# Expert weight streaming: a seven-slot ring for the two unrolled passes, with finer-grained final loads

A Trainium2 kernel in raw Bass, reviewed for correctness before it was run.

## The reference

~~~python
import math
import jax, jax.numpy as jnp
from jax import lax
import numpy as np
D_MODEL = 2048
BATCH = 1
SEQ = 256
DEPTH = 1
DEC_BATCH = 8
DEC_SEQ = 4
PAST_LEN = 2048
PAGE_SIZE = 128
N_HEADS = 16
HEAD_DIM = 64
ATTN_WIDTH = N_HEADS * HEAD_DIM
POOL_WIDTH = D_MODEL - ATTN_WIDTH
IN_WIDTH = 3 * ATTN_WIDTH + POOL_WIDTH
POOL_WINDOWS = (2, 4, 8, 16)
N_POOL_GROUPS = len(POOL_WINDOWS)
POOL_GROUP_WIDTH = POOL_WIDTH // N_POOL_GROUPS
POOL_BUF = max(POOL_WINDOWS) - 1
DILATED = ((128, 1), (512, 4), (2048, 16))
MAX_WINDOW = max(w for w, _ in DILATED)
QBLOCK = 128
NUM_BUCKETS = 32
MAX_DISTANCE = MAX_WINDOW
N_GROUPS = 4
EXPERTS_PER_GROUP = 4
N_EXPERTS = N_GROUPS * EXPERTS_PER_GROUP
TOP_K_INNER = 2
D_EXPERT = 512
EPS = 1e-6
SCALE = HEAD_DIM ** -0.5
NEG_INF = -1e30
kernel_name = 'hymba_pool_dilated_hmoe_step'
def _rms_norm(x, g):
    xf = x.astype(jnp.float32)
    y = xf * lax.rsqrt(jnp.mean(xf * xf, axis=-1, keepdims=True) + EPS)
    return (y * g.astype(jnp.float32)).astype(x.dtype)
def _rel_bucket(dist):
    max_exact = NUM_BUCKETS // 2
    df = jnp.maximum(dist, 1).astype(jnp.float32)
    large = max_exact + (jnp.log(df / max_exact) / math.log(MAX_DISTANCE / max_exact)
                         * (NUM_BUCKETS - max_exact)).astype(jnp.int32)
    large = jnp.minimum(large, NUM_BUCKETS - 1)
    return jnp.where(dist < max_exact, dist, large)
def _branch_bias(rel_bias, dilation, n_steps):
    j = jnp.arange(n_steps + 1, dtype=jnp.int32)
    return rel_bias[_rel_bucket(j * dilation)].astype(jnp.float32)
def _mixer_inputs(x, ln1_w, w_in, q_norm_w, k_norm_w):
    n, L, _ = x.shape
    z = _rms_norm(x, ln1_w) @ w_in
    q = z[..., :ATTN_WIDTH].reshape(n, L, N_HEADS, HEAD_DIM)
    k = z[..., ATTN_WIDTH:2 * ATTN_WIDTH].reshape(n, L, N_HEADS, HEAD_DIM)
    v = z[..., 2 * ATTN_WIDTH:3 * ATTN_WIDTH].reshape(n, L, N_HEADS, HEAD_DIM)
    u = z[..., 3 * ATTN_WIDTH:]
    return _rms_norm(q, q_norm_w), _rms_norm(k, k_norm_w), v, u
def _softmax_stats(scores, valid):
    s = jnp.where(valid, scores, NEG_INF)
    m = jnp.max(s, axis=-1, keepdims=True)
    p = jnp.exp(s - m)
    den = jnp.sum(p, axis=-1, keepdims=True)
    return p / den, m[..., 0] + jnp.log(den[..., 0])
def _dilated_prompt(q, k, v, bias_j, dilation, n_steps):
    b, s, h, hd = q.shape
    L = s // dilation
    n = b * dilation
    nb = -(-L // QBLOCK)
    lp = nb * QBLOCK
    def to_res(t):
        return t.reshape(b, L, dilation, h, hd).transpose(0, 2, 1, 3, 4).reshape(n, L, h, hd)
    qb = jnp.pad(to_res(q), ((0, 0), (0, lp - L), (0, 0), (0, 0))).reshape(n, nb, QBLOCK, h, hd)
    def key_windows(t):
        tp = jnp.pad(to_res(t), ((0, 0), (QBLOCK, lp - L), (0, 0), (0, 0)))
        tp = tp.reshape(n, nb + 1, QBLOCK, h, hd)
        return jnp.concatenate([tp[:, :-1], tp[:, 1:]], axis=2)
    kw, vw = key_windows(k), key_windows(v)
    qi = jnp.arange(QBLOCK)[:, None]
    kk = jnp.arange(2 * QBLOCK)[None, :]
    j = qi + QBLOCK - kk
    key_pos = jnp.arange(nb)[:, None, None] * QBLOCK - QBLOCK + kk[None]
    valid = ((j >= 0) & (j <= n_steps))[None] & (key_pos >= 0)
    bias = bias_j[jnp.clip(j, 0, n_steps)].transpose(2, 0, 1)
    scores = jnp.einsum('nbqhd,nbkhd->nbhqk', qb, kw,
                        preferred_element_type=jnp.float32) * SCALE + bias[None, None]
    p, lse = _softmax_stats(scores, valid[None, :, None])
    o = jnp.einsum('nbhqk,nbkhd->nbqhd', p, vw.astype(jnp.float32))
    lse = lse.transpose(0, 1, 3, 2)
    def from_res(t):
        t = t.reshape((n, lp) + t.shape[3:])[:, :L]
        t = t.reshape((b, dilation, L) + t.shape[2:]).swapaxes(1, 2)
        return t.reshape((b, s) + t.shape[3:])
    return from_res(o), from_res(lse)
def _dilated_sample(q, k_all, v_all, bias_j, dilation, n_steps, q_offset):
    T = q.shape[1]
    steps = jnp.arange(n_steps + 1)
    idx = (q_offset + jnp.arange(T))[:, None] - steps[None, :] * dilation
    valid = idx >= 0
    idx = jnp.maximum(idx, 0)
    kg = k_all[:, idx]
    vg = v_all[:, idx]
    scores = jnp.einsum('bthd,btjhd->bhtj', q, kg,
                        preferred_element_type=jnp.float32) * SCALE + bias_j.T[None, :, None, :]
    p, lse = _softmax_stats(scores, valid[None, None])
    o = jnp.einsum('bhtj,btjhd->bthd', p, vg.astype(jnp.float32))
    return o, lse.transpose(0, 2, 1)
def _merge_branches(results):
    o = jnp.stack([r[0] for r in results])
    lse = jnp.stack([r[1] for r in results])
    w = jax.nn.softmax(lse, axis=0)
    return jnp.sum(w[..., None] * o, axis=0)
def _pool_mix(u, prefix, start, w_pool, pool_scale):
    n, L, C = u.shape
    comb = jnp.concatenate([prefix.astype(u.dtype), u], axis=1)
    cs = jnp.cumsum(comb.astype(jnp.float32), axis=1)
    cs = jnp.concatenate([jnp.zeros((n, 1, C), jnp.float32), cs], axis=1)
    uf = u.astype(jnp.float32)
    pos = start + jnp.arange(L)
    parts = []
    for gi, w in enumerate(POOL_WINDOWS):
        sl = slice(gi * POOL_GROUP_WIDTH, (gi + 1) * POOL_GROUP_WIDTH)
        win_sum = cs[:, POOL_BUF + 1:POOL_BUF + 1 + L, sl] - cs[:, POOL_BUF + 1 - w:POOL_BUF + 1 - w + L, sl]
        cnt = jnp.minimum(pos + 1, w).astype(jnp.float32)[None, :, None]
        parts.append(win_sum / cnt - uf[..., sl])
    d = jnp.stack(parts, axis=2)
    y = jnp.einsum('nlgc,gce->nlge', d, w_pool.astype(jnp.float32)).reshape(n, L, C)
    y = y * pool_scale.astype(jnp.float32)
    return y.astype(u.dtype), comb[:, -POOL_BUF:]
def _hier_moe(h, w_rg, b_rg, w_re, b_re, w_gate, w_up, w_down):
    n, L, D = h.shape
    hf = h.reshape(n * L, D)
    lg = (hf @ w_rg).astype(jnp.float32) + b_rg.astype(jnp.float32)
    pg = jax.nn.softmax(lg, axis=-1)
    g_top = jnp.argmax(lg, axis=-1)
    p_top = jnp.take_along_axis(pg, g_top[:, None], axis=-1)[:, 0]
    le = ((hf @ w_re).astype(jnp.float32) + b_re.astype(jnp.float32)).reshape(-1, N_GROUPS, EXPERTS_PER_GROUP)
    le_g = jnp.take_along_axis(le, g_top[:, None, None], axis=1)[:, 0]
    top_v, top_i = lax.top_k(le_g, TOP_K_INNER)
    pe = jax.nn.softmax(top_v, axis=-1)
    eidx = g_top[:, None] * EXPERTS_PER_GROUP + top_i
    gates = jnp.sum(jax.nn.one_hot(eidx, N_EXPERTS, dtype=jnp.float32)
                    * (p_top[:, None] * pe)[..., None], axis=1)
    a = jnp.einsum('nd,edf->nef', hf, w_gate)
    b = jnp.einsum('nd,edf->nef', hf, w_up)
    hid = jax.nn.silu(a) * b * gates[..., None].astype(a.dtype)
    y = jnp.einsum('nef,efd->nd', hid, w_down)
    return y.reshape(n, L, D)
def _block_output(x, attn, pool, w_o, ln2_w, w_rg, b_rg, w_re, b_re, w_gate, w_up, w_down):
    n, L, _ = x.shape
    mix = jnp.concatenate([attn.reshape(n, L, ATTN_WIDTH).astype(x.dtype), pool.astype(x.dtype)], axis=-1)
    x = x + mix @ w_o
    return x + _hier_moe(_rms_norm(x, ln2_w), w_rg, b_rg, w_re, b_re, w_gate, w_up, w_down)
def setup_inputs(seed: int = 0) -> dict:
    key = jax.random.key(seed)
    ks = jax.random.split(key, 24)
    win_buf = min(MAX_WINDOW, PAST_LEN)
    nrm = jax.random.normal
    def w(k, shape, fan_in):
        return nrm(k, shape, jnp.float32) * fan_in ** -0.5
    return {
        'x_prompt': nrm(ks[0], (BATCH, SEQ, D_MODEL), jnp.float32),
        'x_sample': nrm(ks[1], (DEC_BATCH, DEC_SEQ, D_MODEL), jnp.float32),
        'cache_k': nrm(ks[2], (DEPTH, DEC_BATCH, win_buf, N_HEADS, HEAD_DIM), jnp.float32),
        'cache_v': nrm(ks[3], (DEPTH, DEC_BATCH, win_buf, N_HEADS, HEAD_DIM), jnp.float32),
        'state_pool': nrm(ks[4], (DEPTH, DEC_BATCH, POOL_BUF, POOL_WIDTH), jnp.float32),
        'rel_bias': 0.5 * nrm(ks[5], (NUM_BUCKETS, N_HEADS), jnp.float32),
        'ln1_w': 1.0 + 0.1 * nrm(ks[6], (DEPTH, D_MODEL), jnp.float32),
        'w_in': w(ks[7], (DEPTH, D_MODEL, IN_WIDTH), D_MODEL),
        'q_norm_w': 1.0 + 0.1 * nrm(ks[8], (DEPTH, HEAD_DIM), jnp.float32),
        'k_norm_w': 1.0 + 0.1 * nrm(ks[9], (DEPTH, HEAD_DIM), jnp.float32),
        'w_pool': w(ks[10], (DEPTH, N_POOL_GROUPS, POOL_GROUP_WIDTH, POOL_GROUP_WIDTH), POOL_GROUP_WIDTH),
        'pool_scale': 1.0 + 0.1 * nrm(ks[11], (DEPTH, POOL_WIDTH), jnp.float32),
        'w_o': w(ks[12], (DEPTH, D_MODEL, D_MODEL), D_MODEL),
        'ln2_w': 1.0 + 0.1 * nrm(ks[13], (DEPTH, D_MODEL), jnp.float32),
        'w_router_group': w(ks[14], (DEPTH, D_MODEL, N_GROUPS), D_MODEL),
        'b_router_group': 0.01 * nrm(ks[15], (DEPTH, N_GROUPS), jnp.float32),
        'w_router_expert': w(ks[16], (DEPTH, D_MODEL, N_EXPERTS), D_MODEL),
        'b_router_expert': 0.01 * nrm(ks[17], (DEPTH, N_EXPERTS), jnp.float32),
        'w_gate': w(ks[18], (DEPTH, N_EXPERTS, D_MODEL, D_EXPERT), D_MODEL),
        'w_up': w(ks[19], (DEPTH, N_EXPERTS, D_MODEL, D_EXPERT), D_MODEL),
        'w_down': w(ks[20], (DEPTH, N_EXPERTS, D_EXPERT, D_MODEL), D_EXPERT),
    }
def reference(x_prompt, x_sample, cache_k, cache_v, state_pool, rel_bias, ln1_w, w_in,
              q_norm_w, k_norm_w, w_pool, pool_scale, w_o, ln2_w, w_router_group,
              b_router_group, w_router_expert, b_router_expert, w_gate, w_up, w_down):
    biases = [_branch_bias(rel_bias, d, w // d) for (w, d) in DILATED]
    xp, xs = x_prompt, x_sample
    kp_l, vp_l, pp_l, ks_l, vs_l, ps_l = [], [], [], [], [], []
    for l in range(DEPTH):
        moe_w = (w_router_group[l], b_router_group[l], w_router_expert[l], b_router_expert[l],
                 w_gate[l], w_up[l], w_down[l])
        q, k, v, u = _mixer_inputs(xp, ln1_w[l], w_in[l], q_norm_w[l], k_norm_w[l])
        attn = _merge_branches([_dilated_prompt(q, k, v, bj, d, w // d)
                                for (w, d), bj in zip(DILATED, biases)])
        zeros_prefix = jnp.zeros((u.shape[0], POOL_BUF, u.shape[2]), u.dtype)
        pool, pbuf = _pool_mix(u, zeros_prefix, 0, w_pool[l], pool_scale[l])
        keep = min(MAX_WINDOW, xp.shape[1])
        kp_l.append(k[:, -keep:])
        vp_l.append(v[:, -keep:])
        pp_l.append(pbuf)
        xp = _block_output(xp, attn, pool, w_o[l], ln2_w[l], *moe_w)
        q, k, v, u = _mixer_inputs(xs, ln1_w[l], w_in[l], q_norm_w[l], k_norm_w[l])
        k_all = jnp.concatenate([cache_k[l].astype(k.dtype), k], axis=1)
        v_all = jnp.concatenate([cache_v[l].astype(v.dtype), v], axis=1)
        q_offset = cache_k.shape[2]
        attn = _merge_branches([_dilated_sample(q, k_all, v_all, bj, d, w // d, q_offset)
                                for (w, d), bj in zip(DILATED, biases)])
        pool, sbuf = _pool_mix(u, state_pool[l], PAST_LEN, w_pool[l], pool_scale[l])
        ks_l.append(k)
        vs_l.append(v)
        ps_l.append(sbuf)
        xs = _block_output(xs, attn, pool, w_o[l], ln2_w[l], *moe_w)
    return (xp, xs, jnp.stack(kp_l), jnp.stack(vp_l), jnp.stack(pp_l),
            jnp.stack(ks_l), jnp.stack(vs_l), jnp.stack(ps_l))
_drawn_inputs = setup_inputs
def setup_inputs(seed=0):
    import zlib
    import numpy as np
    out = dict(_drawn_inputs(seed))
    spreads = {}
    factors = {'q_norm_w': 2.925, 'b_router_group': 64.0, 'b_router_expert': 9.675}
    for name, (base, spread) in spreads.items():
        noise = np.random.default_rng([zlib.crc32(name.encode()), seed]).standard_normal(out[name].shape)
        drawn = base * np.exp(spread * noise) if base else spread * noise
        out[name] = __import__('jax').numpy.asarray(drawn.astype(out[name].dtype))
    for name, factor in factors.items():
        out[name] = (out[name] * factor).astype(out[name].dtype)
    return out
~~~

## The kernel before

This version passed the check below.

Parts that the change does not touch are left out, as marked.

~~~python
from contextlib import ExitStack
import math
import numpy as np
import concourse.bass as bass
from concourse import mybir
from concourse.alu_op_type import AluOpType as ALU
F32 = mybir.dt.float32
I32 = mybir.dt.int32
BF16 = mybir.dt.bfloat16
ACT = mybir.ActivationFunctionType
AX = mybir.AxisListType
P = 128
D = 2048
DC = D // P
SEQ, DEC_B, DEC_T, PAST = 256, 8, 4, 2048
NS = DEC_B * DEC_T
TOK = SEQ + NS
CHUNKS = [(0, 128), (128, 128), (256, 32)]
H, HD = 16, 64
PAIRS = H // 2
AW = H * HD
PW = D - AW
IN_W = 3 * AW + PW
TILE = 512
POOL_W = (2, 4, 8, 16)
BUF = 15
GW = PW // 4
NB = 32
EPS = 1e-6
SCALE = HD ** -0.5
NEG = -1e30
FE = 512
NG, EPG = 4, 4
NE = NG * EPG
SLOTS = 6
SLOT = 4096
NEAR = 128
SLOT3 = 3
NKEY = 11
KCOLS = NKEY * P
GV = 9
CAP = 64
RUN = 4
NQ = 24
PASSES = 3
# ... lines 46 to 57 left out
def shape_constants():
# ... lines 59 to 73 left out
    owner = np.tile(np.arange(NS) // 4, 4)
# ... lines 75 to 111 left out
class Steps:
# ... lines 113 to 118 left out
    def settle(self):
        self.eng.wait_ge(self.sem, self.n if self.turn is None else self.turn + self.n)
    def begin(self, turn, per):
        self.outer, self.per = self.n, per
# ... lines 123 to 130 left out
def build(nc, a, o, ctx):
    def sb(name, shape, dt=F32):
        return ctx.enter_context(nc.sbuf_tensor(name, shape, dt))
    def sem(name):
        return ctx.enter_context(nc.semaphore(name))
    ring = sb("ring", [P, SLOTS, SLOT])
    HT = sb("HT", [P, DC * TOK])
    X = sb("X", [P, 3 * D])
    Z = sb("Z", [P, 3 * IN_W])
# ... lines 140 to 147 left out
    PS = ctx.enter_context(nc.psum_tensor("PS", [P, 8, TILE], F32))
    KT, QK, zT = aux[:, 0:AW], aux[:, AW:AW + 768], aux[:, 3200:3200 + 2 * TOK]
    SF = aux[:, 1792:3200].rearrange("p (a n) -> p a n", n=P)
# ... lines 151 to 175 left out
    OS = X[:, 5120:5376]
    qT, kT = X[:, 5376:5632], X[:, 5632:5888]
    PP = Pf[:, 0:768].rearrange("p (b n) -> p b n", b=2)
    PPT = QK[:, :].rearrange("p (b n) -> p b n", b=2)
# ... lines 180 to 184 left out
    T = ring[:, 4, :].rearrange("p (h n) -> p h n", h=H)
# ... lines 186 to 190 left out
    R = X[:, 5264:5264 + 460]
    LG = X[0:20, 5728:5728 + TOK]
    R2 = X[:, 6016:6144]
    Pm = Z[:, 2048:3200].rearrange("p (c k n) -> p c k n", c=3, k=3)
    GT = gates[:, 0:(NQ + 2) * GV].rearrange("p (n v) -> p n v", v=GV)
    GS = [gates[:, (NQ + 2 + n) * GV:(NQ + 3 + n) * GV] for n in range(2)]
    XG = [X[:, n * D:(n + 1) * D] for n in range(2)]
    HTG = [v.rearrange("p (c t) -> p c t", t=4 * CAP) for v in (HT[:, 0:4096], Z[:, 4096:8192])]
    OUT = [Z[:, 8192 + 2048 * n:10240 + 2048 * n] for n in range(2)]
    SGT = [Z[:, 256 * n:256 * n + 256].rearrange("p (h t) -> p h t", t=P) for n in range(2)]
    SIL, HID = Z[:, 512:1024], Z[:, 1024:1536]
    HIDT = Z[:, 1536:2048].rearrange("p (f t) -> p f t", t=P)
    SR, SG = Z[:, 3200:3456], Z[:, 3456:3712]
    selb = [ranks[:, 2 * P + 12 + 16 * c:2 * P + 28 + 16 * c] for c in range(PASSES)]
    slot_no = route[:, 2 * P + 1:2 * P + 1 + CAP]
    g_scr = nc.dram_tensor("g_scr", (H, 384), F32).ap()
    q_scr = nc.dram_tensor("q_scr", (NS, AW), F32).ap()
    near_scr = nc.dram_tensor("near_scr", (P, 512), F32).ap()
    xT_scr = nc.dram_tensor("xT_scr", (P, DC * TOK), F32).ap()
    x1_scr = nc.dram_tensor("x1_scr", (TOK, D), F32).ap()
    landed = [sem(f"landed{s}") for s in range(SLOTS + 3)]
    x_in = [sem(f"x_in{k}") for k in range(3)]
    const_in, state_in, ln2_in = sem("const_in"), sem("state_in"), sem("ln2_in")
    one_in, keys_in, T_in, pool_in = (sem(n) for n in ("one_in", "keys_in", "T_in", "pool_in"))
    g_stored, route_in = sem("g_stored"), sem("route_in")
    x1_stored, x1_last = sem("x1_stored"), sem("x1_last")
    xT_kept, xT_stored, xT_in = sem("xT_kept"), sem("xT_stored"), [sem(f"xT_in{g}") for g in range(4)]
    stored, pstored = sem("stored"), sem("pstored")
    dve_step, act_step = sem("dve_step"), sem("act_step")
    squares, root_in, roots = sem("squares"), sem("root_in"), sem("roots")
    h_turned, h_moved = sem("h_turned"), sem("h_moved")
    rms_ready = sem("rms_ready")
# ... lines 223 to 230 left out
        sem(n) for n in ("kt_turned", "ktn", "near_done", "near_moved", "new_done", "new_moved"))
    scored, sm_in, sm_exp, sm_norm, sm_turned, ptn_moved, ptm_moved = (
        sem(n) for n in ("scored", "sm_in", "sm_exp", "sm_norm", "sm_turned", "ptn_moved", "ptm_moved"))
    v_in = [sem(f"v_in{n}") for n in range(2)]
    vn_in, o_zero, o_done, os_moved, sOT, ot_moved = (
        sem(n) for n in ("vn_in", "o_zero", "o_done", "os_moved", "sOT", "ot_moved"))
    d_done, d_moved, y_done, y_moved = (sem(n) for n in ("d_done", "d_moved", "y_done", "y_moved"))
    pT, qk_moved, pS, s_added, p_negmax, p_exp, p_inv, p_norm = (
        sem(n) for n in ("pT", "qk_moved", "pS", "s_added", "p_negmax", "p_exp", "p_inv", "p_norm"))
    pPT, ppt_moved, pO, po_moved = (sem(n) for n in ("pPT", "ppt_moved", "pO", "po_moved"))
    tables_in, down_part = sem("tables_in"), sem("down_part")
    wo_done, x1T_done, x1_turned, rows_moved = (sem(n) for n in ("wo_done", "x1T_done", "x1_turned", "rows_moved"))
    rl_done, rl_moved, lgT_done, expd = sem("rl_done"), sem("rl_moved"), sem("lgT_done"), sem("expd")
    exp_in, oh_ready, rank_done, pm_ready, idx_done, idx_ready, gates_ready = (
        sem(n) for n in ("exp_in", "oh_ready", "rank_done", "pm_ready", "idx_done", "idx_ready", "gates_ready"))
    idx_copied, pool_turn, rows_ready = sem("idx_copied"), sem("pool_turn"), sem("rows_ready")
    targets_ready = sem("targets_ready")
    gathered = [sem(f"gathered{n}") for n in range(2)]
    part_done, part_added, piece_in, half_out = (sem(n) for n in ("part_done", "part_added", "piece_in", "half_out"))
    scattered = [sem(f"scattered{n}") for n in range(2)]
    htg_turned, htg_moved, gs_ready = (sem(n) for n in ("htg_turned", "htg_moved", "gs_ready"))
    sr_ready, sgt_done, sgt_moved, sel_ready, erank_done, combined, out_moved = (
        sem(n) for n in ("sr_ready", "sgt_done", "sgt_moved", "sel_ready", "erank_done", "combined", "out_moved"))
    g0_used, u0_used, d0_used = sem("g0_used"), sem("u0_used"), sem("d0_used")
    gate_done, up_done, sil_ready, hid_ready = sem("gate_done"), sem("up_done"), sem("sil_ready"), sem("hid_ready")
    hidT_done, hidT_moved, down_done, out_rows = sem("hidT_done"), sem("hidT_moved"), sem("down_done"), sem("out_rows")
    w_in_t = a["w_in"][0].rearrange("(c p) n -> p c n", p=P)
    w_o_t = a["w_o"][0].rearrange("(c p) n -> p c n", p=P)
    xp_t = a["x_prompt"][0].rearrange("(c p) d -> p c d", p=P)
    xs_t = a["x_sample"].rearrange("b t d -> (b t) d")
    def load_columns(q, w_t, col, par):
        for half in range(2):
            s = 2 * par + half
            q.dma_start(ring[:, s, :].rearrange("p (c n) -> p c n", n=TILE),
                        w_t[:, half * 8:half * 8 + 8, col:col + TILE]).then_inc(landed[s], 16)
    def mid_rows(q, name, b, dst, done):
        q.dma_start(dst, a[name][0, b, PAST - 512:PAST - NEAR].rearrange("(s p) h d -> p s (h d)", p=P)).then_inc(done, 16)
    def far_rows(q, name, b, dst, done):
        src = a[name][0, b, 0:PAST - 512].rearrange("(s x j) h d -> x s j (h d)", j=16, x=32)
        for t in range(DEC_T):
            q.dma_start(dst[t:P:4, :, :], src[:, :, t, :]).then_inc(done, 16)
    def near_rows(q, name, b, dst, done):
        q.dma_start(dst, a[name][0, b, PAST - NEAR:PAST].rearrange("p h d -> p (h d)")).then_inc(done, 16)
    def k_landed(n):
        return sum(64 if m % 2 else 16 for m in range(n % 3, n + 1, 3))
    ORDER = (0, 2, 1)
    TURN_BANKS = (6, 7, 2, 3)
    LAST_BANKS = (2, 7, 0, 1)
    FIRST_BANKS = (7, 2, 5, 1)
    block = ctx.enter_context(nc.Block())
    BASE_WO = [4] * 4
    BASE_MOE = [n + 2 for n in BASE_WO] + [0] * 5
    slots = [ring[:, n, :] for n in range(SLOTS)] + [aux[:, :], Z[:, 4096:8192], Z[:, 8192:12288]]
    FIRST_SLOTS = (4, 5, 6, 0, 1, 2, 3, 7, 8, 4, 5, 0)
    LATER_SLOTS = (1, 2, 3, 4, 5, 0, 1, 2, 3, 4, 5, 0)
    QUARTERS = ((g0_used, 0), (gate_done, 0), (u0_used, 0), (up_done, 1), (d0_used, 1), (down_done, 1))
    def slot_of(first, it, k, j):
        if first and k == 0:
            n = FIRST_SLOTS[j]
            return n, 16 * (BASE_MOE[n] + 1 + j // 9)
        n = LATER_SLOTS[j]
        return n, it * 128 + 16 * (BASE_MOE[n] + 2 * k + (j + 3) // 6)
    @block.sync
    def _(sp):
        sp.dma_start(x_rows[:, 0, :], xp_t[:, 0, :]).then_inc(x_in[0], 16)
        sp.dma_start(x_rows[0:NS, 2, :], xs_t).then_inc(x_in[2], 16)
        sp.dma_start(x_rows[:, 1, :], xp_t[:, 1, :]).then_inc(x_in[1], 16)
        sp.dma_start(c_one, a["c_bias"]).then_inc(one_in, 16)
        for par in range(2):
            load_columns(sp, w_in_t, par * TILE, par)
        sp.dma_start(c_keys, a["c_keys"][:, 0:KCOLS]).then_inc(keys_in, 16)
        sp.dma_start(relB[32:41], a["c_keys"][32:41, KCOLS:KCOLS + P]).then_inc(keys_in, 16)
        sp.dma_start(relB[0:32].rearrange("p (b h) -> p b h", h=H),
                     a["small"][0:32, 572:588].unsqueeze(1).to_broadcast([32, DEC_B, H])).then_inc(keys_in, 16)
        def keys(n):
            (far_rows if n % 2 else mid_rows)(sp, "cache_k", n // 2, k_tile[n % 3], k_in[n % 3])
        def queries(b):
            for t in range(DEC_T):
                sp.dma_start(q_tile[b % 2][t:P:4, :],
                             q_scr[b * DEC_T + t:b * DEC_T + t + 1, :].to_broadcast([32, AW])).then_inc(q_in[b % 2], 16)
# ... lines 311 to 313 left out
        sp.wait_ge(h_turned, 12)
        sp.wait_ge(squares, 3)
        near_rows(sp, "cache_k", 0, near_k, near_in)
        keys(2)
# ... lines 318 to 320 left out
        for n in range(3, 2 * DEC_B):
            sp.wait_ge(k_used, n - 2)
            if n % 2 == 0 and n > 2:
                queries(n // 2)
            keys(n)
# ... lines 326 to 349 left out
        for b in range(2, DEC_B):
            sp.wait_ge(o_done, b - 1)
            values(b)
        sp.wait_ge(o_done, DEC_B - 1)
        load_columns(sp, w_o_t, 0, 0)
        sp.wait_ge(xT_stored, 16 * 4)
        sp.wait_ge(o_done, DEC_B)
        sp.wait_ge(y_done, 8)
        for g in range(4):
            c0, c1 = 4 * g * TOK, 4 * (g + 1) * TOK
            sp.dma_start(X[:, c0:c1], xT_scr[:, c0:c1]).then_inc(xT_in[g], 16)
        load_columns(sp, w_o_t, TILE, 1)
        sp.wait_ge(pO, PAIRS)
        sp.wait_ge(sOT, DEC_B)
        sp.wait_ge(y_done, 8)
        sp.dma_start(route, a["c_route"]).then_inc(route_in, 16)
        for par in range(2):
            sp.wait_ge(wo_done, 4 * par + 4)
            load_columns(sp, w_o_t, (2 + par) * TILE, par)
        sp.wait_ge(s_added, 2 * PAIRS)
        def experts(it, par8, first=False, last=False):
            def load(k, j, pieces=0):
                q, e = j // 2, j % 2
                name = ("w_gate", "w_up", "w_down")[q // 2]
                n, _ = slot_of(first, it, k, j)
                w = a[name][0, bass.ds(par8 * 8 + 2 * k + e, 1)]
                if q < 4:
                    dst = slots[n].rearrange("p (q n) -> p q n", n=RUN * TILE)
                    src = w.rearrange("a (q p c) n -> p (a q) (c n)", p=P, c=RUN)
                else:
                    dst = slots[n].rearrange("p (f n) -> p f n", n=D)
                    src = w.rearrange("a (f p) n -> p (a f) n", p=P)
                half = q % 2
                if not pieces:
                    sp.dma_start(dst, src[:, half * 2:half * 2 + 2, :]).then_inc(landed[n], 16)
                else:
                    r = pieces - 1
                    sp.dma_start(dst[:, r:r + 1, :], src[:, half * 2 + r:half * 2 + r + 1, :]
                                 ).then_inc(landed[n] if r else piece_in, 16)
            def quarter_done(k, q):
                done, ahead = QUARTERS[q]
                sp.wait_ge(done, it * 4 + (k + 1 + ahead))
            for k in range(4):
                for j in range(12):
                    if first and k == 0:
                        if j == 2:
                            sp.wait_ge(o_done, DEC_B)
                            sp.wait_ge(pO, PAIRS)
                        elif j == 3:
                            sp.wait_ge(wo_done, 12)
                        elif j == 5:
                            sp.wait_ge(wo_done, 16)
                        elif j == 7:
                            sp.wait_ge(x1_stored, 16 * 8)
                            sp.wait_ge(x1_last, 32)
                            sp.wait_ge(squares, 3 + 15)
                            sp.wait_ge(gathered[0], 16)
                        elif j in (9, 11):
                            quarter_done(0, j // 2 - 4)
                    elif first and k == 1 and j in (0, 1, 2):
                        if j != 1:
                            quarter_done(0, 2 + j // 2)
                    elif j % 2 == 0 or first and k == 1 and j == 3:
                        quarter_done(k - 1 if j < 6 else k, (j // 2 + 3) % 6)
                    if last and k == 3 and j in (6, 7):
                        for e in range(2):
                            load(k, 6 + e, j - 5)
                    else:
                        load(k, j)
        experts(0, 0, first=True)
        experts(1, 1, last=True)
        sp.wait_ge(idx_ready, 1)
        most = sp.value_load(pidx[0:1, 52:53], min_val=0, max_val=2 * TOK)
        with sp.If(most > P):
            with sp.Fori(1, 2 * PASSES) as c:
                with sp.Fori(0, 2) as j:
                    experts(c * 2 + j, j)
    @block.gpsimd
    def _(pool):
        for r in range(4):
            for q in range(DC // RUN):
                pool.dma_start(ln2R[32 * r:32 * r + 32, RUN * q:RUN * q + RUN].unsqueeze(2),
                               a["small"][:, 16 + 4 * q + r:17 + 4 * q + r].rearrange("(p c) n -> p c n", c=RUN),
                               allow_slow_non_contiguous=True).then_inc(ln2_in, 16)
        pool.dma_start(o["pool_sample"][0, :, 0:BUF - DEC_T, :], a["state_pool"][0, :, DEC_T:BUF, :]).then_inc(pstored, 16)
        pool.wait_ge(normed, 1)
        pool.dma_start(q_scr, z[0:NS, 2, 0:AW]).then_inc(q_stored, 16)
        for b in range(DEC_B):
            pool.wait_ge(near_moved, b + 1)
            for j in range(4):
                pool.dma_start(bass.AP(near_scr.tensor, (b * H + 2 * j) * 512, [[128, 8], [4096, 2], [1, 128]]),
                               near_s[b % 2][32 * j:32 * j + 8, :].rearrange("p (i n) -> p i n", i=2)
                               ).then_inc(near_out[b % 2], 16)
# ... lines 443 to 452 left out
        for b in range(DEC_B):
            pool.dma_start(o["pool_sample"][0, b, BUF - DEC_T:BUF, :],
                           z[b * DEC_T:(b + 1) * DEC_T, 2, 3 * AW:IN_W]).then_inc(pstored, 16)
        def stage_rows(col, target, n, nth):
            at = 53 + 2 * n + target
            pool.tensor_copy(pidx[:, at:at + 1],
                             pidx[:, bass.ds(col + (NQ + 2) * target, 1)]).then_inc(idx_copied, 1)
            pool.wait_ge(idx_copied, nth)
        def gather(n, at=None):
            at = 53 + 2 * n if at is None else at
            pool.indirect_dma_start(
                out=XG[n], out_offset=None, in_=x1_scr,
                in_offset=bass.IndirectOffsetOnAxis(ap=pidx[:, at:at + 1], axis=0),
            ).then_inc(gathered[n], 16)
        def scatter_columns(half):
            to = bass.IndirectOffsetOnAxis(ap=pidx[:, 57:58], axis=0)
            return pool.indirect_dma_start(out=o["y"].rearrange("t (h d) -> (t h) d", h=2), out_offset=to,
                                           in_=XG[1][:, half * D // 2:(half + 1) * D // 2], in_offset=None,
                                           element_offset=half * D // 2)
        def scatter(n, added):
            to = bass.IndirectOffsetOnAxis(ap=pidx[:, 54 + 2 * n:55 + 2 * n], axis=0)
            if added:
                return pool.indirect_dma_start(out=o["y"], out_offset=to, in_=XG[n], in_offset=None,
                                               compute_op=ALU.add)
            return pool.indirect_dma_start(out=o["y"], out_offset=to, in_=XG[n], in_offset=None)
        def experts(it, last=False, added=False):
            for n in range(2):
                stage_rows(it * 2 + n, 1, n, it * 4 + (2 * n + 3))
                if last and n:
                    pool.wait_ge(scattered[0], it * 16 + 16)
                    pool.wait_ge(out_rows, it * 8 + 10)
                    scatter_columns(0).then_inc(half_out, 16)
                    pool.wait_ge(out_rows, it * 8 + 12)
                    scatter_columns(1).then_inc(scattered[1], 16)
# ... lines 487 to 501 left out
        pool.dma_start(x1_scr[0:SEQ, D - P:D].rearrange("(c p) d -> p c d", p=P),
                       z[:, 0:2, D - P:D]).then_inc(x1_last, 16)
        pool.dma_start(x1_scr[SEQ:TOK, D - P:D], z[0:NS, 2, D - P:D]).then_inc(x1_last, 16)
        pool.wait_ge(rows_ready, 1)
        pool.wait_ge(x1_stored, 16 * 8)
        pool.wait_ge(x1_last, 32)
        pool.sem_inc(idx_copied, 2)
        gather(0, 0)
        pool.wait_ge(gathered[0], 16)
        gather(1, 1)
        pool.wait_ge(targets_ready, 1)
# ... lines 513 to 516 left out
        with pool.If(most > P):
            stage_rows(5, 0, 1, 10)
            pool.wait_ge(half_out, 16)
            pool.wait_ge(scattered[1], 32)
            pool.sem_inc(pool_turn, 1)
# ... lines 522 to 531 left out
            for n in range(2):
                pool.wait_ge(gathered[n], 16 * (4 * PASSES + 1))
        pool.wait_ge(gathered[0], 16 * 3)
        pool.wait_ge(half_out, 16)
        pool.wait_ge(scattered[1], 32)
    @block.scalar
    def _(act):
# ... lines 539 to 545 left out
        def row_squares(k):
            m = CHUNKS[k][1]
            act.wait_ge(x_in[k], 16)
            act.activation(Z[0:m, k * D:(k + 1) * D], x_rows[0:m, k, 0:D], ACT.Square,
                           accum_out=stat[0:m, k:k + 1]).then_inc(squares, 1)
        row_squares(0)
        row_squares(2)
# ... lines 553 to 564 left out
        act.dma_start(g_scr, gS).then_inc(g_stored, 16)
        def block_out(i, q, done, turn0):
            act.wait_ge(done, 8 * i + (q + 1))
            act.wait_ge(zT_turned, 8 * i + (8 * turn0 + q + 1))
            act.activation(zTs[:, q % 2, :], PS[:, q % 2, 0:TOK], ACT.Copy).then_inc(zT_moved, 1)
# ... lines 570 to 648 left out
        for i in range(PAIRS):
# ... lines 650 to 659 left out
            if i + 1 < PAIRS:
                heads_turned(i + 1)
            act.wait_ge(o_done, i + 1)
            act.wait_ge(sOT, i)
            act.activation(OS, PS[:, 4, 0:256], ACT.Copy).then_inc(os_moved, 1)
            act.wait_ge(pPT, i + 1)
            act.activation(PPT, PS[:, 0:2, 0:384], ACT.Copy).then_inc(ppt_moved, 1)
            if i >= 2:
                pool_out(i - 2)
            act.wait_ge(pO, i + 1)
            act.activation(hT[:, i, 0:SEQ], PS[:, 4, 256:512], ACT.Copy).then_inc(po_moved, 1)
        for k in range(6, 8):
# ... lines 672 to 674 left out
        for t in range(5):
            c0, c1 = (t * TILE, min(t * TILE + TILE, D - P)) if t < 4 else (D - P, D)
            for k, (t0, m) in enumerate(CHUNKS):
                act.wait_ge(rows_moved, 3 * t + k + 1 if t < 4 else (13, 13, 14)[k])
                act.activation(z[0:m, k, D + c0:D + c1], z[0:m, k, c0:c1], ACT.Square,
                               accum_out=stat[0:m, 140 + 5 * k + t:141 + 5 * k + t]).then_inc(squares, 1)
            if t < 4:
                act.dma_start(x1_scr[0:SEQ, c0:c1].rearrange("(c p) d -> p c d", p=P),
                              z[:, 0:2, c0:c1]).then_inc(x1_stored, 16)
                act.dma_start(x1_scr[SEQ:TOK, c0:c1], z[0:NS, 2, c0:c1]).then_inc(x1_stored, 16)
        act.wait_ge(rl_done, 1)
        act.activation(LG, PS[0:20, 5, 0:TOK], ACT.Copy).then_inc(rl_moved, 1)
        act.wait_ge(root_in, 8)
        act.activation(stat[:, 4:7], stat[:, 4:7], ACT.Sqrt).then_inc(roots, 1)
        for n in range(2):
            act.wait_ge(exp_in, n + 1)
            v = R[:, 60:72] if n == 0 else R[:, 132:135]
            act.activation(v, v, ACT.Exp).then_inc(expd, 1)
        def prepared(n, nth):
            act.wait_ge(sgt_done, nth)
            act.activation(SGT[n], PS[:, 7, 0:256].rearrange("p (h t) -> p h t", t=P), ACT.Copy).then_inc(sgt_moved, 1)
        def experts(it, last=False):
            for k in range(4):
                if k % 2 and not (last and k == 3):
# ... lines 699 to 703 left out
                for q in range(4):
                    if q < 3:
                        act.wait_ge(down_part, it * 12 + (3 * k + q + 1))
                    else:
                        act.wait_ge(down_done, it * 4 + (k + 2))
                    act.activation(OUT[k % 2][:, q * TILE:(q + 1) * TILE], PS[:, 3 + q, :], ACT.Copy).then_inc(out_moved, 1)
        act.wait_ge(x1_stored, 16 * 8)
        act.wait_ge(x1_last, 32)
        prepared(0, 1)
        experts(0)
# ... lines 714 to 722 left out
    def _(pe):
# ... lines 724 to 743 left out
        def column_block(i, q):
# ... lines 745 to 752 left out
            for half in range(2):
                s = 2 * (q // 4) + half
                if q % 4 == 0:
                    pe.wait_ge(landed[s], 16 * i + 16)
                w = ring[:, s, :].rearrange("p (c n) -> p c n", n=TILE)
                for c in range(8):
# ... lines 759 to 863 left out
        def windows(i):
# ... lines 865 to 875 left out
            mm(bank[:, 256:288], z[0:NS, 2, u0:u0 + P],
               c_pool[0:NS, 1664 + g * 32:1696 + g * 32], False, True).then_inc(d_done, 1)
        def group_map(k):
            g, eh = k // 2, k % 2
# ... lines 880 to 901 left out
        for i in range(PAIRS):
# ... lines 903 to 913 left out
            if i + 1 < PAIRS:
                turn_heads(i + 1)
            outputs(i, (7, 3, 4, 5)).then_inc(o_done, 1)
            pe.wait_ge(p_norm, 2 * i + 2)
            if i:
# ... lines 919 to 934 left out
            for par in range(2):
                v0 = 2 * AW + i * P + 64 * par
                mm(PS[64 * par:64 * par + 64, 4, 256:512], z[:, 0, v0:v0 + 64], PPT[:, par, 0:256], True, False)
                ins = mm(PS[64 * par:64 * par + 64, 4, 384:512], z[:, 1, v0:v0 + 64], PPT[:, par, 256:384], False, True)
            ins.then_inc(pO, 1)
        for k in range(6, 8):
            group_map(k)
        pe.wait_ge(po_moved, PAIRS)
        pe.wait_ge(y_moved, 8)
        pe.wait_ge(ot_moved, DEC_B)
# ... lines 945 to 956 left out
        for n in range(DC):
            if n >= 2:
                pe.wait_ge(x1T_done, n - 1)
            for half in range(2):
                s = 2 * (n // 4 % 2) + half
                if n % 4 == 0:
                    pe.wait_ge(landed[s], 16 * (n // 8) + 16 * (BASE_WO[s] + 1))
                w = ring[:, s, :].rearrange("p (c n) -> p c n", n=TILE)
                for c in range(8):
# ... lines 966 to 968 left out
                if half == 0 and n:
                    turn_column(n - 1)
                    router_block(n - 1)
            ins.then_inc(wo_done, 1)
        turn_column(DC - 1)
        router_block(DC - 1)
# ... lines 975 to 985 left out
        ins.then_inc(rank_done, 1)
        def pass_table(c, bank, at, col0, n_col):
            for k in range(3):
                ins = mm(PS[:, bank, at + n_col * c:at + n_col * (c + 1)], Pm[:, c, k, :],
                         R[:, col0 + n_col * k:col0 + n_col * (k + 1)], k == 0, k == 2)
            ins.then_inc(idx_done, 1)
# ... lines 992 to 1001 left out
        expert_ranks(0, 2)
        def select(n, j, bank):
            for i in range(2):
                c = 2 * j + i
                q0 = c // RUN * RUN * P
                ins = mm(PS[:, bank, 256 * i:256 * i + 256], XG[n][:, q0 + c % RUN:q0 + RUN * P:RUN], SR, True, True)
            ins.then_inc(htg_turned, 1)
        def turn_gates():
            for h in range(2):
                ins = pe.transpose(PS[:, 7, h * P:(h + 1) * P], SG[:, h * P:(h + 1) * P], eye)
            ins.then_inc(sgt_done, 1)
        def first_select(j):
            if j >= 4:
                pe.wait_ge(htg_moved, j - 3)
            select(0, j, FIRST_BANKS[j % 4])
        def first_gates():
            pe.wait_ge(gates_ready, 1)
            pass_table(0, 4, 128, 232, 16)
            pe.wait_ge(gates_ready, 2)
            turn_gates()
        def experts(it, first=False, last=False):
            def up(k, bank, w_half, done):
                at = [slot_of(first, it, k, 4 * bank + 2 * w_half + e) for e in range(2)]
                split = last and k == 3 and bank and w_half
                if split:
                    pe.wait_ge(piece_in, 32)
                else:
                    for n, count in at:
                        pe.wait_ge(landed[n], count)
                w = [slots[n].rearrange("p (c n) -> p c n", n=TILE) for n, _ in at]
                for c in range(8):
                    cc = w_half * 8 + c
                    if split and c == 4:
                        for n, count in at:
                            pe.wait_ge(landed[n], count)
                    for e in range(2):
                        col = (2 * (k % 2) + e) * CAP
                        ins = mm(PS[64 * e:64 * e + 64, bank, :], HTG[k // 2][:, cc, col:col + CAP], w[e][:, c, :],
                                 cc == 0, cc == DC - 1)
                ins.then_inc(done, 1)
            def turn_hidden(k):
                pe.wait_ge(hid_ready, it * 4 + (k + 1))
                for f in range(4):
                    ins = pe.transpose(PS[:, 2, f * P:(f + 1) * P], HID[:, f * P:(f + 1) * P], eye)
                ins.then_inc(hidT_done, 1)
            def down(k, half):
                if half == 0:
                    pe.wait_ge(hidT_moved, it * 4 + (k + 1))
                    if k:
                        pe.wait_ge(out_moved, it * 16 + 4 * k)
                at = [slot_of(first, it, k, 8 + 2 * half + e) for e in range(2)]
                for n, count in at:
                    pe.wait_ge(landed[n], count)
                w = [slots[n].rearrange("p (f n) -> p f n", n=D) for n, _ in at]
                for g in range(8):
                    f, q = (g % 2, g // 2) if half else (g // 4, g % 4)
                    ff = half * 2 + f
                    for e in range(2):
                        ins = mm(PS[64 * e:64 * e + 64, 3 + q, :], HIDT[:, ff, 64 * e:64 * e + 64],
                                 w[e][:, f, q * TILE:(q + 1) * TILE], ff == 0, ff == 3)
                    if half and f and q < 3:
                        ins.then_inc(down_part, 1)
                ins.then_inc((d0_used, down_done)[half], 1)
            def prepare_next(k, j):
                n = k // 2
                if j == 0:
                    pe.wait_ge(gathered[1 - n], it * 16 + 16 * (n + 1))
                    pe.wait_ge(sgt_moved, it * 2 + (n + 2))
                else:
                    pe.wait_ge(htg_moved, it * 16 + (8 * n + j + 8))
                select(1 - n, j, 7)
            def combine(n):
                pe.wait_ge(sgt_moved, it * 2 + (n + 1))
                for q in range(4):
# ... lines 1076 to 1084 left out
            def combine_early(q):
# ... lines 1086 to 1090 left out
                else:
                    pe.wait_ge(part_added, q - 1)
                mm(PS[:, 7 if q % 2 else 2, :], SGT[1][:, 0, :], OUT[0][:, q * TILE:(q + 1) * TILE],
                   True, True).then_inc(part_done, 1)
            def combine_late(q):
                if q < 2:
                    pe.wait_ge(part_added, q + 3)
                pe.wait_ge(out_moved, it * 16 + (q + 13))
                mm(PS[:, LAST_BANKS[q], :], SGT[1][:, 1, :], OUT[1][:, q * TILE:(q + 1) * TILE],
                   True, True).then_inc(combined, 1)
            for k in range(4):
                n, second = k // 2, k % 2
                if last and k == 3:
                    up(k, 0, 0, g0_used)
                    combine_early(0)
# ... lines 1106 to 1153 left out
                if second:
                    prepare_next(k, 7)
                    combine(n)
        pe.wait_ge(gathered[0], 16)
        pe.wait_ge(sr_ready, 1)
        experts(0, first=True)
# ... lines 1160 to 1162 left out
        with pe.If(most > P):
            pe.wait_ge(sr_ready, 5)
            pe.wait_ge(out_rows, 20)
            turn_gates()
            pe.wait_ge(gathered[0], 16 * 3)
            pe.wait_ge(sgt_moved, 5)
            for j in range(8):
# ... lines 1170 to 1182 left out
    def _(dve):
# ... lines 1184 to 1186 left out
        for n in range(12):
# ... lines 1188 to 1190 left out
            dve.tensor_tensor(hT[:, 4 * g:4 * g + 4, t0:t0 + m],
                              PS[:, TURN_BANKS[n % 4], 0:4 * m].rearrange("p (c t) -> p c t", c=4),
                              ln1T[:, 4 * g:4 * g + 4].unsqueeze(2).to_broadcast([P, 4, m]),
                              ALU.mult).then_inc(h_moved, 1)
        dve.wait_ge(squares, 3)
        dve.tensor_scalar(stat[:, 4:7], stat[:, 0:3], 1.0 / D, EPS, ALU.mult, ALU.add).then_inc(root_in, 1)
        dve.wait_ge(roots, 1)
# ... lines 1198 to 1201 left out
        PARTS = ((NS, 2, 3, 48), (P, 0, 2, 16))
# ... lines 1203 to 1256 left out
        SEGS = ((0, near), (1, mid), (2, new), (3, far))
# ... lines 1258 to 1282 left out
        for n, (bank, c0, s0, ns, own) in enumerate(((6, 0, 0, 3, own4), (6, 384, 3, 1, own32), (7, 0, 4, 3, own4))):
            dve.wait_ge(sm_turned, bank - 4)
            dve.tensor_tensor(PTm[:, s0:s0 + ns, :, :].rearrange("p s b (h t) -> p (s b h) t", t=4),
                              PS[:, bank, c0:c0 + ns * P].unsqueeze(2).to_broadcast([P, ns * P, 4]),
# ... lines 1287 to 1290 left out
        for i in range(PAIRS):
# ... lines 1292 to 1298 left out
            settle()
            dve.tensor_scalar(stat[:, 68:72], stat[:, 84:88], -1.0, None, ALU.mult).then_inc(p_negmax, 1)
            dve.wait_ge(p_exp, 4 * i + 4)
            dve.reciprocal(stat[:, 88:92], stat[:, 76:80]).then_inc(p_inv, 1)
# ... lines 1303 to 1318 left out
        did(dve.tensor_tensor(wr, wr, ln2T.unsqueeze(2).to_broadcast([P, DC, 20]), ALU.mult))
        dve.wait_ge(pO, PAIRS)
        did(dve.memset(R, 0.0))
        did(dve.memset(pidx[:, NQ:NQ + 2], 0))
# ... lines 1323 to 1328 left out
        def column_added(c):
            dve.wait_ge(wo_done, c + 1)
            if c % 4 == 0:
                dve.wait_ge(xT_in[c // 4], 16)
# ... lines 1333 to 1344 left out
        dve.tensor_copy(z[0:NS, 2, D - P:D], PS[0:NS, 6, 2 * P:3 * P]).then_inc(rows_moved, 1)
        dve.wait_ge(squares, 3 + 15)
        did(dve.tensor_reduce(stat[:, 0:3], stat[:, 140:155].rearrange("p (k t) -> p k t", t=5), AX.X, ALU.add))
        settle()
# ... lines 1349 to 1354 left out
        L = col(0, 20)
# ... lines 1356 to 1406 left out
        def rows_of(c):
            of = PS[:, 4 if c else 6, 64 + 12 * c:76 + 12 * c]
            got, miss = R[:, 328 + 12 * c:340 + 12 * c], R[:, 208 + 4 * c:212 + 4 * c]
            at = pidx[:, 8 * c:8 * c + 8].rearrange("p (h g) -> p h g", g=4)
            dve.tensor_copy(at, both(of[:, 0:4])).then_inc(rows_ready, 1)
            step(dve.tensor_copy(got, of))
            did(dve.tensor_copy(GT[:, 8 * c:8 * c + 8, 4].rearrange("p (h g) -> p h g", g=4), both(got[:, 8:12])))
# ... lines 1414 to 1455 left out
        ins.then_inc(sr_ready, 1)
        def pair_out(n, j, bank):
            dve.tensor_tensor(HTG[n][:, 2 * j:2 * j + 2, :], PS[:, bank, :].rearrange("p (c t) -> p c t", c=2),
                              ln2R[:, 2 * j:2 * j + 2].unsqueeze(2).to_broadcast([P, 2, 4 * CAP]),
# ... lines 1460 to 1487 left out
        dve.wait_ge(idx_ready, 1)
        dve.wait_ge(x1_stored, 16 * 8)
        dve.wait_ge(x1_last, 32)
        def experts(it, added=False, last=False):
            def places(n):
                dve.tensor_copy(GS[1 - n].unsqueeze(1), GT[:, bass.ds(it * 2 + (n + 1), 1), :]).then_inc(gs_ready, 1)
# ... lines 1494 to 1507 left out
            def rows_out(n):
                for q in range(4):
# ... lines 1510 to 1512 left out
                    if added:
                        dve.tensor_copy(v, PS[:, bank, :]).then_inc(out_rows, 1)
                    else:
                        dve.tensor_tensor(v, PS[:, bank, :], v, ALU.add).then_inc(out_rows, 1)
            for n in range(2):
                hidden(2 * n)
                places(n)
                if last and n:
                    for q in range(4):
                        dve.wait_ge(part_done, q + 1)
                        v = XG[1][:, q * TILE:(q + 1) * TILE]
                        dve.tensor_tensor(v, PS[:, 7 if q % 2 else 2, :], v, ALU.add).then_inc(part_added, 1)
                    hidden(3)
                else:
# ... lines 1527 to 1555 left out
_OUTS = [("y", (TOK + P, D)), ("k_prompt", (1, 1, SEQ, H, HD)), ("v_prompt", (1, 1, SEQ, H, HD)),
# ... lines 1557 to 1575 left out
def kernel(**inputs):
# ... lines 1577 to 1585 left out
    for name, v in given.items():
        v = np.ascontiguousarray(v)
        arrays[f"in_{name}"] = v
        a[name] = nc.dram_tensor(f"in_{name}", v.shape, mybir.dt.from_np(v.dtype), kind="ExternalInput").ap()
    for name, shape in _OUTS:
        o[name] = nc.dram_tensor(f"out_{name}", shape, F32, kind="ExternalOutput").ap()
# ... lines 1592 to 1598 left out
~~~

## The change

The two unrolled expert passes now stream their 96 weight loads through one continuous rotation. All nine buffers are filled once, then seven (the six ring slots and `aux`) are reused in order, so loads run seven deep instead of six. Each load waits only for the quarter that last used its own slot, and landing counts come from a linear load index. For the last expert pair, the second up half and both down halves arrive in two pieces, so that the TensorEngine can start on the first piece sooner. The rare overflow loop keeps its six-slot rotation with a rebased count.

~~~diff
--- before.py
+++ after.py
@@ -245,9 +245,10 @@
         sem(n) for n in ("exp_in", "oh_ready", "rank_done", "pm_ready", "idx_done", "idx_ready", "gates_ready"))
     idx_copied, pool_turn, rows_ready = sem("idx_copied"), sem("pool_turn"), sem("rows_ready")
     targets_ready = sem("targets_ready")
     gathered = [sem(f"gathered{n}") for n in range(2)]
-    part_done, part_added, piece_in, half_out = (sem(n) for n in ("part_done", "part_added", "piece_in", "half_out"))
+    part_done, part_added, half_out = (sem(n) for n in ("part_done", "part_added", "half_out"))
+    piece_in = [sem(f"piece_in{n}") for n in range(3)]
     scattered = [sem(f"scattered{n}") for n in range(2)]
     htg_turned, htg_moved, gs_ready = (sem(n) for n in ("htg_turned", "htg_moved", "gs_ready"))
     sr_ready, sgt_done, sgt_moved, sel_ready, erank_done, combined, out_moved = (
         sem(n) for n in ("sr_ready", "sgt_done", "sgt_moved", "sel_ready", "erank_done", "combined", "out_moved"))
@@ -280,17 +281,23 @@
     block = ctx.enter_context(nc.Block())
     BASE_WO = [4] * 4
     BASE_MOE = [n + 2 for n in BASE_WO] + [0] * 5
     slots = [ring[:, n, :] for n in range(SLOTS)] + [aux[:, :], Z[:, 4096:8192], Z[:, 8192:12288]]
-    FIRST_SLOTS = (4, 5, 6, 0, 1, 2, 3, 7, 8, 4, 5, 0)
+    RING = (4, 5, 6, 0, 1, 2, 3)
     LATER_SLOTS = (1, 2, 3, 4, 5, 0, 1, 2, 3, 4, 5, 0)
+    def ring_slot(i):
+        if i < 9:
+            return (RING + (7, 8))[i], 1
+        return RING[(i - 9) % 7], 2 + (i - 9) // 7
+    LOADS = [sum(ring_slot(i)[0] == n for i in range(12 * NE // 2)) for n in range(SLOTS)]
+    BASE_LATER = [BASE_MOE[n] + LOADS[n] - (15 if n in (1, 2, 3) else 16) for n in range(SLOTS)]
     QUARTERS = ((g0_used, 0), (gate_done, 0), (u0_used, 0), (up_done, 1), (d0_used, 1), (down_done, 1))
-    def slot_of(first, it, k, j):
-        if first and k == 0:
-            n = FIRST_SLOTS[j]
-            return n, 16 * (BASE_MOE[n] + 1 + j // 9)
+    def slot_of(it, k, j):
+        if isinstance(it, int):
+            n, nth = ring_slot(48 * it + 12 * k + j)
+            return n, 16 * (BASE_MOE[n] + nth)
         n = LATER_SLOTS[j]
-        return n, it * 128 + 16 * (BASE_MOE[n] + 2 * k + (j + 3) // 6)
+        return n, it * 128 + 16 * (BASE_LATER[n] + 2 * k + (j + 3) // 6)
     @block.sync
     def _(sp):
         sp.dma_start(x_rows[:, 0, :], xp_t[:, 0, :]).then_inc(x_in[0], 16)
         sp.dma_start(x_rows[0:NS, 2, :], xs_t).then_inc(x_in[2], 16)
@@ -366,13 +373,14 @@
         for par in range(2):
             sp.wait_ge(wo_done, 4 * par + 4)
             load_columns(sp, w_o_t, (2 + par) * TILE, par)
         sp.wait_ge(s_added, 2 * PAIRS)
-        def experts(it, par8, first=False, last=False):
+        def experts(it, par8):
+            last = isinstance(it, int) and it == 1
             def load(k, j, pieces=0):
                 q, e = j // 2, j % 2
                 name = ("w_gate", "w_up", "w_down")[q // 2]
-                n, _ = slot_of(first, it, k, j)
+                n, _ = slot_of(it, k, j)
                 w = a[name][0, bass.ds(par8 * 8 + 2 * k + e, 1)]
                 if q < 4:
                     dst = slots[n].rearrange("p (q n) -> p q n", n=RUN * TILE)
                     src = w.rearrange("a (q p c) n -> p (a q) (c n)", p=P, c=RUN)
@@ -384,44 +392,45 @@
                     sp.dma_start(dst, src[:, half * 2:half * 2 + 2, :]).then_inc(landed[n], 16)
                 else:
                     r = pieces - 1
                     sp.dma_start(dst[:, r:r + 1, :], src[:, half * 2 + r:half * 2 + r + 1, :]
-                                 ).then_inc(landed[n] if r else piece_in, 16)
+                                 ).then_inc(landed[n] if r else piece_in[q - 3], 16)
             def quarter_done(k, q):
                 done, ahead = QUARTERS[q]
                 sp.wait_ge(done, it * 4 + (k + 1 + ahead))
             for k in range(4):
                 for j in range(12):
-                    if first and k == 0:
-                        if j == 2:
-                            sp.wait_ge(o_done, DEC_B)
-                            sp.wait_ge(pO, PAIRS)
-                        elif j == 3:
-                            sp.wait_ge(wo_done, 12)
-                        elif j == 5:
-                            sp.wait_ge(wo_done, 16)
-                        elif j == 7:
-                            sp.wait_ge(x1_stored, 16 * 8)
-                            sp.wait_ge(x1_last, 32)
-                            sp.wait_ge(squares, 3 + 15)
-                            sp.wait_ge(gathered[0], 16)
-                        elif j in (9, 11):
-                            quarter_done(0, j // 2 - 4)
-                    elif first and k == 1 and j in (0, 1, 2):
-                        if j != 1:
-                            quarter_done(0, 2 + j // 2)
-                    elif j % 2 == 0 or first and k == 1 and j == 3:
-                        quarter_done(k - 1 if j < 6 else k, (j // 2 + 3) % 6)
-                    if last and k == 3 and j in (6, 7):
+                    i = 48 * it + 12 * k + j if isinstance(it, int) else None
+                    if i is None:
+                        if j % 2 == 0:
+                            quarter_done(k - 1 if j < 6 else k, (j // 2 + 3) % 6)
+                    elif i == 2:
+                        sp.wait_ge(o_done, DEC_B)
+                        sp.wait_ge(pO, PAIRS)
+                    elif i == 3:
+                        sp.wait_ge(wo_done, 12)
+                    elif i == 5:
+                        sp.wait_ge(wo_done, 16)
+                    elif i == 7:
+                        sp.wait_ge(x1_stored, 16 * 8)
+                        sp.wait_ge(x1_last, 32)
+                        sp.wait_ge(squares, 3 + 15)
+                        sp.wait_ge(gathered[0], 16)
+                    elif i >= 9:
+                        before = i - (9 if i < 16 else 7)
+                        done, ahead = QUARTERS[before // 2 % 6]
+                        sp.wait_ge(done, before // 12 + 1 + ahead)
+                    if last and k == 3 and j >= 6:
                         for e in range(2):
-                            load(k, 6 + e, j - 5)
+                            load(k, j // 2 * 2 + e, 1 + j % 2)
                     else:
                         load(k, j)
-        experts(0, 0, first=True)
-        experts(1, 1, last=True)
+        experts(0, 0)
+        experts(1, 1)
         sp.wait_ge(idx_ready, 1)
         most = sp.value_load(pidx[0:1, 52:53], min_val=0, max_val=2 * TOK)
         with sp.If(most > P):
+            sp.wait_ge(down_done, 9)
             with sp.Fori(1, 2 * PASSES) as c:
                 with sp.Fori(0, 2) as j:
                     experts(c * 2 + j, j)
     @block.gpsimd
@@ -1020,12 +1029,12 @@
             pe.wait_ge(gates_ready, 2)
             turn_gates()
         def experts(it, first=False, last=False):
             def up(k, bank, w_half, done):
-                at = [slot_of(first, it, k, 4 * bank + 2 * w_half + e) for e in range(2)]
+                at = [slot_of(it, k, 4 * bank + 2 * w_half + e) for e in range(2)]
                 split = last and k == 3 and bank and w_half
                 if split:
-                    pe.wait_ge(piece_in, 32)
+                    pe.wait_ge(piece_in[0], 32)
                 else:
                     for n, count in at:
                         pe.wait_ge(landed[n], count)
                 w = [slots[n].rearrange("p (c n) -> p c n", n=TILE) for n, _ in at]
@@ -1048,14 +1057,21 @@
                 if half == 0:
                     pe.wait_ge(hidT_moved, it * 4 + (k + 1))
                     if k:
                         pe.wait_ge(out_moved, it * 16 + 4 * k)
-                at = [slot_of(first, it, k, 8 + 2 * half + e) for e in range(2)]
-                for n, count in at:
-                    pe.wait_ge(landed[n], count)
+                at = [slot_of(it, k, 8 + 2 * half + e) for e in range(2)]
+                split = last and k == 3
+                if split:
+                    pe.wait_ge(piece_in[1 + half], 32)
+                else:
+                    for n, count in at:
+                        pe.wait_ge(landed[n], count)
                 w = [slots[n].rearrange("p (f n) -> p f n", n=D) for n, _ in at]
                 for g in range(8):
-                    f, q = (g % 2, g // 2) if half else (g // 4, g % 4)
+                    f, q = (g % 2, g // 2) if half and not split else (g // 4, g % 4)
+                    if split and g == 4:
+                        for n, count in at:
+                            pe.wait_ge(landed[n], count)
                     ff = half * 2 + f
                     for e in range(2):
                         ins = mm(PS[64 * e:64 * e + 64, 3 + q, :], HIDT[:, ff, 64 * e:64 * e + 64],
                                  w[e][:, f, q * TILE:(q + 1) * TILE], ff == 0, ff == 3)
~~~

## The check

The check is the build for the chip, then a run in the instruction-level simulator with its race detector on. The run must end, and the outputs must be finite and agree with the reference within bounds. The ways it can end:

A. it passes
B. a data race: two accesses to the same memory (SBUF, PSUM or DRAM) that nothing orders, a PSUM bank conflict among them
C. a semaphore race: a wait that different increments can meet, or an increment or clear that is not ordered with a wait and can change what the wait sees
D. deadlock or hang: instructions wait on each other for ever, whether the build finds the cycle, the simulator stops, or the run times out
E. NaN or inf turns up in an output or on the way
F. wrong values: finite, but they differ from the reference by more than the check allows
G. a read of memory that was never written or still holds another tile's data, or an access out of bounds
H. the build refuses the kernel: no space, an operand or instruction that the hardware rules do not allow, or a check of the builder such as low-precision accumulation
I. the chip stops the program with an error

## The review, before the run

**Slot arithmetic.** `ring_slot(i)` gives each of the nine buffers its first load, then `RING[(i - 9) % 7]`. The previous tenant is `i - 9` for i = 9..15 and `i - 7` from 16 on, which is what `before` computes. Slots 7 and 8 are never reused, so HTG[1] and OUT stay clear. The nth values are right: slot 4 is loaded at 0, 9 and 16 with nth 1, 2 and 3.

**Release counts.** `before // 12 + 1 + ahead` is the old `it * 4 + (k + 1 + ahead)` on the linear index. `down_done` ends at 9, matching the new `sp.wait_ge(down_done, 9)` and ACT's `it * 4 + (k + 2)`.

**Overflow loop.** LOADS is 13 for slots 0–3 and 14 for 4–6. BASE_LATER is 3 for slot 0, 4 for slots 1–3 and -2 for slots 4 and 5. At it = 2, slot 1 waits for 16·(16+4) = 16·20 = 16·(6+13+1), which is right. Slot 4 gives 256-16 = 16·15 = 16·(14+1), also right. The negative constant is unusual, but the result stays positive.

**aux.** The old code already used it as a full slot. No expert-phase view shown (XG, HTG, OUT, SGT, HID, SR, SG) lies in it.

**piece_in.** There is one semaphore per quarter, with two increments of 16 against `wait_ge(..., 32)`. The second pieces raise `landed[n]` once per slot, so the counts agree. `down` with `g // 4, g % 4` still closes q = 0..2 with `down_part` and ends on `down_done`.

**Deadlock.** Load i waits only on a quarter whose two loads were issued earlier. No cycle found.

**Final pieces: the least trusted place.** In the last pair, each even j issues the first piece of both experts: `load(k, j // 2 * 2 + e, 1 + j % 2)`. The wait just above covers only index i, the even one. With six slots, both members of a pair replaced members of one quarter, so one wait served both. With seven slots they replace different quarters.

- At j = 6, i = 90 and before = 83. That is quarter 5 of pair 6, so SP waits for `down_done >= 8`.
- SP then issues piece 0 of i = 90 and also of i = 91.
- i = 91 uses RING[82 % 7] = slot 2. Its tenant is i = 84 (75 % 7 = 5, slot 2 as well), gate half 0 of expert 0 in pair 7.
- That tenant is released by `g0_used >= 8`. SP waits for this only at j = 7, after the write has been issued.

The TensorEngine order does not close the gap. `up(k, 0, 0, g0_used)` for k = 3 is followed directly by `combine_early(0)`, which multiplies OUT[0] from k = 2. So `down(2, 1)`, whose end raises `down_done` to 8, comes before `up(3, 0, 0)`. When SP passes its wait, that matmul group still has to read all of slot 2, while the DMA writes columns 0..2047 of it.

The new write is not ordered after load 84's own write either. SP never waits on `landed`, and the Trainium skill's "DMA: Bandwidth & Descriptors" says that two DMAs on one queue are not ordered without a completion wait.

The same hole repeats twice:
- j = 8 writes the slot of i = 93 (tenant 86, `gate_done >= 8`) after only `g0_used >= 8`.
- j = 10 writes the slot of i = 95 (tenant 88, `u0_used >= 8`) after only `gate_done >= 8`.

Queue backlog may let the matmuls read before the bytes change, so values could still come out right. The race detector needs an ordering edge, and none exists. These loads are in the unconditional `experts(1, 1)`, so every run reaches them.

Chances: A 8%, B 82%, C 3%, D 2%, E 0.5%, F 2.5%, G 1%, H 1%, I 0%.

Forecast: B

## The result

The version failed with a data race.

~~~text
RaceCondition: Single-core race (core 0)
WRITE(ring) without proper synchronization with prior op WRITE(ring) that updates landed2 to 288, but this WRITE only waited on landed2 >= 272. Both are SDMA packets (numbered per (queue, engine) ring, over the whole run, in the order their producers registered them): prior is packets on HWDGE queue of SP (qSPDynamicHW) engines 0,1,2,3,4,5,6,7,8,9,10,11,12,13,14,15 (#238 on engine 0); current is packets on HWDGE queue of SP (qSPDynamicHW) engines 0,1,2,3,4,5,6,7,8,9,10,11,12,13,14,15 (#245 on engine 0): same ring (engine 0), but no packet from #238 up to (not including) #245 carries DMB or WB, [cut]
Prior Instruction I-417 :  SP DMACopy wait:S[u0_used]>=7 out=[dt.float32@ring_set+8192:[[24576, 128], [2048, 2], [1, 2048]]] in=[dt.float32@in_w_gate_set+14680064:[[2048, 128], [262144, 2], [1, 2048]]] queue=qSPDynamicHW mode=Copy oob_is_err=True cce_op=AluOpType.bypass single_packet=False ant_dge_precooked=True  update:S[landed2]+=16
Current Instruction I-430 :  SP DMACopy out=[dt.float32@ring_set+8192:[[24576, 128], [1, 2048]]] in=[dt.float32@in_w_up_set+16252928:[[2048, 128], [1, 2048]]] queue=qSPDynamicHW mode=Copy oob_is_err=True cce_op=AluOpType.bypass single_packet=False ant_dge_precooked=True  update:S[piece_in0]+=16
~~~

## The repair

A later version passed the same check. Against the failing version:

~~~diff
--- before.py
+++ after.py
@@ -410,19 +410,20 @@
                         sp.wait_ge(wo_done, 12)
                     elif i == 5:
                         sp.wait_ge(wo_done, 16)
                     elif i == 7:
                         sp.wait_ge(x1_stored, 16 * 8)
                         sp.wait_ge(x1_last, 32)
                         sp.wait_ge(squares, 3 + 15)
                         sp.wait_ge(gathered[0], 16)
                     elif i >= 9:
-                        before = i - (9 if i < 16 else 7)
+                        both = 1 if last and k == 3 and j in (6, 8, 10) else 0
+                        before = i + both - (9 if i < 16 else 7)
                         done, ahead = QUARTERS[before // 2 % 6]
                         sp.wait_ge(done, before // 12 + 1 + ahead)
                     if last and k == 3 and j >= 6:
                         for e in range(2):
                             load(k, j // 2 * 2 + e, 1 + j % 2)
                     else:
                         load(k, j)
         experts(0, 0)
         experts(1, 1)
~~~

## Why

**The fault.** In the last pair (it = 1, k = 3), every even j from 6 issues the first piece of both experts, and every odd j the second pieces: `load(k, j // 2 * 2 + e, 1 + j % 2)`. The wait before it is worked out for one load index only: `before = i - (9 if i < 16 else 7)`. At an even j this covers the slot of load i. The slot of load i + 1, written by the same trip, gets its wait only at the next j.

In the old six-slot rotation the two loads of the split pair replaced the two loads of one quarter, so one wait served both. With seven ring slots, an even i has an odd tenant index i - 7. The tenants of i and i + 1 are then the second load of one quarter and the first load of the next.

**The reported pair.**
- At j = 6, i = 90 and before = 83. 83 // 2 % 6 = 5, so SP waits for `down_done` >= 8.
- SP then issues the first pieces of loads 90 and 91. Load 91 goes to RING[82 % 7] = slot 2, whose tenant is load 84.

The tool's addresses agree:
- The prior write is at `ring_set+8192`, which is slot 2. Its source offset 14680064 is 14 · 1048576, the gate weights of expert 14 from the first half. That is load 84: it = 1, k = 3, j = 0. Its wait `u0_used` >= 7 follows from before = 77.
- Its landing count is 16·(6 + 12) = 288.
- The current write has source offset 16252928, which is 15.5 · 1048576: the up weights of expert 15, second half. It updates `piece_in0` and carries no wait of its own. That is the first piece of load 91.
- "Only waited on landed2 >= 272" is 16·17, the count of load 77, slot 2's earlier tenant. SP knows that much through the TensorEngine, which waited for load 77 before it raised a semaphore SP waited on. Nothing tells SP that load 84 has landed, and the shared queue gives no order.

The TensorEngine's read of load 84 is unordered as well. It is the gate group that ends in the eighth `g0_used`, which SP awaits only at j = 7. The checker stopped at the write against the write.

**The repair.** `both` is 1 at j = 6, 8 and 10 of the last pair, so the wait is computed for load i + 1:
- j = 6: before = 84, `g0_used` >= 8;
- j = 8: before = 86, `gate_done` >= 8;
- j = 10: before = 88, `u0_used` >= 8.

For slot 2, `g0_used` >= 8 means the TensorEngine has waited for `landed2` >= 288 and has finished its matmuls on that load. Both the write-write and the read-write hole close. This is a cure, not a way of quieting the checker.

The new wait replaces the one for load i rather than joining it. At j = 6 that is enough because the TensorEngine brings `down_done` to 8 before it brings `g0_used` to 8. At j = 8 and j = 10 the quarter that frees load i's slot (`g0_used` >= 8, then `gate_done` >= 8) was already awaited two trips earlier. The repaired version passed the check.

The odd trips are unchanged. Their waits were already those of load i, and now repeat what the even trip waited for. The ring mapping, `LOADS`, `BASE_LATER`, the three `piece_in` semaphores and the wait `down_done` >= 9 were not touched, and the repaired version passed with them.

**Not settled.** The holes at j = 8 and j = 10 follow from the same arithmetic, but the run stopped before reporting them (not run). Whether the bytes would really have been overwritten too early is not shown. The check's run does not settle whether the overflow loop under `most > P` was entered.

## On a chip

It could do harm: the new up weights may land in slot 2 while the TensorEngine still has to read gate weights there, or before load 84's own write, giving wrong expert outputs without an error. This rests on the code and on the Trainium skill's "DMA: Bandwidth & Descriptors", which says that DMAs on one queue are not ordered without a completion wait. No chip run is shown, and the backlog of earlier loads might hide it.

## The review in hindsight

The review was right, on the letter and on the place. The deciding step was to compare what one trip writes with what its wait covers: "The wait just above covers only index i, the even one." It then counted j = 6 out to load 91, slot 2 and tenant 84, exactly the pair the tool printed. It also saw that the write was unordered against load 84's own write, the form that the checker reported, and not only against the matmuls.

One small slip: it says LOADS is "14 for 4–6", but the list is built for `range(SLOTS)`, six entries, so slot 6 has none. Nothing depended on it.

## What to carry to other kernels

When a rotation changes its number of buffers, recompute for each wait which earlier tenants it releases. A wait shared by two loads may have been right only because both replaced buffers freed by the same event. Where one trip issues several DMAs, list every destination, and check for each DMA that the waits before it cover the earlier use of its own destination. Sharing a DMA queue does not order two writes to one buffer; look for a wait, made by the issuing engine before it issues the later one, that implies the earlier one has landed and been read.
